# A change to a kernel

A Trainium2 kernel in raw Bass. Each change is traced through the code before it is run; then its result is given, and at the end why.

## The inputs

From the reference program:

~~~python
D_MODEL = 2048
BATCH = 1
SEQ = 256
DEPTH = 1
DEC_BATCH = 8
DEC_SEQ = 4
PAST_LEN = 2048
PAGE_SIZE = 128
GDN_HEADS = 8
GDN_DK = 128
GDN_DV = 128
GDN_CONV = 4
MLSTM_HEADS = 8
MLSTM_DK = 128
MLSTM_DV = 128
D_FF = 5632
FFN_CONV = 3
CHUNK = 64
EPS = 1e-6
GDN_QK = GDN_HEADS * GDN_DK
GDN_V = GDN_HEADS * GDN_DV
GDN_QKV = 2 * GDN_QK + GDN_V
ML_QK = MLSTM_HEADS * MLSTM_DK
ML_V = MLSTM_HEADS * MLSTM_DV
ML_QKV = 2 * ML_QK + ML_V
IN_SIZES = (GDN_QKV, GDN_V, GDN_HEADS, GDN_HEADS, ML_QKV, MLSTM_HEADS, MLSTM_HEADS, ML_V, D_MODEL, D_MODEL)
IN_COLS = sum(IN_SIZES)
kernel_name = 'hybrid_gdn_mlstm_convffn_step'
~~~

The reference program's inputs, by name, type and shape:

~~~text
x_prompt: float32 [1, 256, 2048]
x_sample: float32 [8, 4, 2048]
state_gdn_conv: float32 [1, 8, 3, 3072]
state_gdn_S: float32 [1, 8, 8, 128, 128]
state_ml_C: float32 [1, 8, 8, 128, 128]
state_ml_n: float32 [1, 8, 8, 128]
state_ml_m: float32 [1, 8, 8]
state_ffn_conv: float32 [1, 8, 2, 11264]
norm_mix_w: float32 [1, 2048]
w_in: float32 [1, 2048, 12320]
gdn_conv_w: float32 [1, 4, 3072]
gdn_A_log: float32 [1, 8]
gdn_dt_bias: float32 [1, 8]
gdn_norm_w: float32 [1, 128]
w_branch_a: float32 [1, 1024, 2048]
ml_b_i: float32 [1, 8]
ml_b_f: float32 [1, 8]
w_branch_b: float32 [1, 1024, 2048]
w_out: float32 [1, 2048, 2048]
norm_ffn_w: float32 [1, 2048]
w_up: float32 [1, 2048, 11264]
ffn_conv_w: float32 [1, 3, 11264]
w_down: float32 [1, 5632, 2048]
norm_final_w: float32 [2048]
~~~

## The kernel

This version passes the check below. Parts that the changes do not touch are left out, as marked.

~~~python
import itertools
import concourse.bass as bass
from concourse import mybir
from concourse.alu_op_type import AluOpType as ALU
from contextlib import ExitStack
P = 128
F32 = mybir.dt.float32
F32R = mybir.dt.float32r
ACT = mybir.ActivationFunctionType
EPS = 1e-6
NEG = -1e30
SIG_MIN = -40.0
# ... lines 13 to 18 left out
PREP_AT = [17 + 28 * h for h in range(8)]
SCAN_AT = [45 + 28 * h for h in range(8)]
MLSTM_AT = [274 + 14 * h for h in range(8)]
class Steps:
    def __init__(self, sem, names):
        self.sem, self.names, self.at = sem, names.split(), 0
        assert len(set(self.names)) == len(self.names)
    def done(self, name):
        assert self.names[self.at % len(self.names)] == name, (name, self.names[self.at % len(self.names)])
        self.at += 1
        return self.sem, 1
    def after(self, name, r=0):
        return self.sem, r * len(self.names) + self.names.index(name) + 1
    def before(self, r):
        return self.sem, r * len(self.names)
class Lane:
    def __init__(self, start, work):
        self.start, self.work = start, work
        self.due = next(work, None)
    def upto(self, slot):
        while self.due is not None and self.start + self.due <= slot:
            self.due = next(self.work, None)
    def finish(self):
        while self.due is not None:
            self.due = next(self.work, None)
def build(nc, a, o):
    D = a["w_in"].shape[1]
    KT = D // P
    TP = a["x_prompt"].shape[1]
    NB, L = a["x_sample"].shape[0], a["x_sample"].shape[1]
    TS = NB * L
    T = TP + TS
    CH = 128
    NCH = TP // CH
    H = a["state_gdn_S"].shape[2]
# ... lines 54 to 71 left out
    TB = T * 4
    NG = 512
# ... lines 74 to 81 left out
    w_in, w_ba, w_bb, w_out, w_up, w_down = (
# ... lines 83 to 90 left out
    CHUNKS = [4, 4, 3]
# ... lines 92 to 94 left out
    with ctx:
# ... lines 96 to 122 left out
        whi = nc.alloc_sbuf_tensor_at("w_hi", [P, 4, 4, P], F32R, offset=b_hi)
        wlo = nc.alloc_sbuf_tensor_at("w_lo", [P, 4, 4, P], F32R, offset=b_lo)
        whi2 = nc.alloc_sbuf_tensor_at("w_hi_2", [P, 4, 4, P], F32R, offset=b_zm)
        wlo2 = nc.alloc_sbuf_tensor_at("w_lo_2", [P, 4, 4, P], F32R, offset=b_zm + 4 * 4 * P * 4)
        def tiles(name, at, n, dt=F32):
# ... lines 128 to 135 left out
        x2 = tiles("x2", b_zm + 2 * H * TB, KT)
        f_hi, f_lo = tiles("f_hi", b_gq, KT, F32R), tiles("f_lo", b_gq + KT * TB, KT, F32R)
        u_hi, u_lo = tiles("u_hi", b_h, KT, F32R), tiles("u_lo", b_h + KT * TB, KT, F32R)
# ... lines 139 to 189 left out
        s1c.at = s1c.end - size_of([H, 3, T])
# ... lines 191 to 217 left out
        vn = [sy.put(f"v_new{i}", [P, P]) for i in range(2)]
# ... lines 219 to 256 left out
        ps = ctx.enter_context(nc.psum_tensor("products", [P, 4, NG], F32))
        pm = ctx.enter_context(nc.psum_tensor("mixer", [P, 4, NG], F32))
        bo, bw, bu = pm[:, 3], ps[:, 2], ps[:, 3]
        def sem(name):
            return ctx.enter_context(nc.semaphore(name))
        landed = [sem(f"unit_landed_{s}") for s in range(4)]
        hi_ready, lo_ready = sem("block_hi_ready"), sem("block_lo_ready")
        blocks, bank_free = sem("blocks_multiplied"), sem("bank_free")
# ... lines 265 to 274 left out
        st_a = Steps(sem("start_act"), " ".join(f"hi{f}" for f in range(KT)) + " "
                     + " ".join(f"sq{g} sx{g}" for g in range(4)) + " smhi0 smhi1 rln rexp smhi2 smhi3")
        st_d = Steps(sem("start_dve"), "nw " + " ".join(f"lo{f}" for f in range(KT))
                     + " sq0 sq1 sq2 sq3 cw nw2 ns old0 old1 s1 s2 diag smlo0 smlo1 smlo2 smlo3")
        st_t = Steps(sem("start_pe"), "norm " + " ".join(f"x{f}" for f in range(KT)) + " consts old r small0 small1 small2 small3")
        LEVELS = range(1, NLEV)
        old_p = Steps(sem("gdn_old_pool"), "put")
        prep_a = Steps(sem("prep_act"), "c0 c1 c2 lr si1 si2 sz d1 d2 rn1 rn2 kg0 kg1 x0a x0b kg2 psb1s psb1 xt1s "
                       + " ".join(f"xt{l - 1} psb{l}" for l in LEVELS[1:]) + " xt5 psb6")
        prep_d = Steps(sem("prep_dve"), " ".join(f"cv{t}{j}" for j in range(1, GC) for t in range(3))
                       + " d0 d1 d2 bd1 bd2 k q ke qe bv0 bv1 bv2 at1 at2 n0a n0b xt1 xt2 pt1 pt2 n1a n1b n2 xx1s xx1 "
                       + " ".join(f"n{l + 1} xx{l}" for l in LEVELS[1:-1]) + " xx5 xx6")
        prep_p = Steps(sem("prep_pool"), "la lb sq ec1 ec2 k4 kq0 kq1 x4")
        prep_t = Steps(sem("prep_pe"), "last norm tr kk kq x0 trs " + " ".join(f"p{l} xx{l}" for l in LEVELS) + " p6 xx6")
        scan_a = Steps(sem("scan_act"), "vn0 vn1 ks_s vn_s sqo rs1 rs2 hi")
        scan_d = Steps(sem("scan_dve"), "S0 R1 S1 rs go ss1 ss2 lo")
        scan_p = Steps(sem("scan_pool"), "vnm goz")
        scan_t = Steps(sem("scan_pe"), "T0 u0 k1 T1 ksS u1 trS TS oS nrm Ss1 Ss2")
        ma = Steps(sem("mlstm_act"), "d1 d2 kw0 kw1 kw2 v0 ct0 ct1 so1 so2 so3 abs cq cp hi")
        md_ = Steps(sem("mlstm_dve"), "so D0 D0b D1 Ds pt1 pt2 qw prs prm C0 np ns ns2 mx rc h ho cs1 cs2 cs3 cs4 lo")
        mp = Steps(sem("mlstm_pool"), "kv4 km cs")
        mt = Steps(sem("mlstm_pe"), "ktr vtr kq ct0 ct1 num ns den cq so cp C")
        gate_a = Steps(sem("gates_act"), "expA abs exp ln beta eG er4 er wi emt fw sw")
        gate_d = Steps(sem("gates_dve"), "smr lin mi sp g G gl1 gl2 colsA colsB colsE nbA nbB lf b c mm1 mm2 bl1 bl2 ml1 ml2 "
                       + "mnew negmx wi1 emt fw sw1 sw2 ksc4 ksc colsC colsD colsF")
        gate_t = Steps(sem("gates_pe"), "cols cols2")
        no_t, no_a = Steps(sem("n_pe"), "tr"), Steps(sem("n_act"), "s p")
        br_a = Steps(sem("branch_act"), "sa0 sa1 sb0 sb1 hi0 hi1 sa2 sa3 sb2 sb3 hi2 hi3")
        pads_zero = sem("gdn_pads_zero")
# ... lines 304 to 310 stand in the diff
        n2_d = Steps(sem("norm2_dve"), "w")
        up_t = Steps(sem("up_pe"), "old")
        up_d = Steps(sem("up_dve"), "og " + " ".join(f"g{m} gc{m}a gc{m}b" for m in range(4)) + " ov "
                     + " ".join(f"v{m} vc{m}a vc{m}b ac{m}a ac{m}b lo{m}" for m in range(4)))
        up_a = Steps(sem("up_act"), " ".join(f"g{m} sg{m}" for m in range(4)) + " "
                     + " ".join(f"v{m} hi{m}" for m in range(4)))
        up_p = Steps(sem("up_pool"), "g1 g2 v1 v2")
        dn_p = Steps(sem("down_pool"), "sel")
        dn_t, dn_a = Steps(sem("down_pe"), "tr"), Steps(sem("down_act"), "r")
        pl_t, pl_a = Steps(sem("last_p_pe"), "tr"), Steps(sem("last_p_act"), "r")
        fin_p = Steps(sem("final_pool"), " ".join(f"sq{f} add{f}" for f in range(KT - 1)) + " s4")
        y_t = Steps(sem("y_pe"), " ".join(f"t{f}" for f in range(KT - 1)) + " sum sums t15")
        y_a = Steps(sem("y_act"), "w0 ws0 " + " ".join(f"w{f} ws{f} r{f - 1}" + (" rs%d" % (f // 4 - 1) if f % 4 == 0 else "") for f in range(1, KT - 1))
                    + " r14 q qs ln exp lns exps s10 s11")
        y_d = Steps(sem("y_dve"), "w15 ws15 s00 r15 rs3 s01 ss")
        def seqs(ap, step, lo, hi):
            return ap.rearrange("p (b s) -> p b s", s=step)[:, :, lo:hi]
        def seqs3(ap, step, lo, hi):
# ... lines 329 to 337 left out
        def one(t, i):
            return t[:, bass.ds(i, 1)].rearrange("p a t -> p (a t)")
# ... lines 340 to 343 left out
        def in_four(ap):
            return ap.rearrange("p (r t) -> p r t", t=TS)
# ... lines 346 to 353 left out
        def front(eng, each, lanes, lanes_first=False):
            for slot in range(SLOTS):
                if lanes_first:
                    for lane in lanes:
                        lane.upto(slot)
                each(slot)
                if not lanes_first:
                    for lane in lanes:
                        lane.upto(slot)
            for lane in lanes:
                lane.finish()
        block = ctx.enter_context(nc.Block())
        @block.sync
        def _(sp):
            def unit(src, k, nk, n, q, s, first=False):
                if not first:
                    sp.wait_ge(lo_ready, 16 * q + 4 * s - 12)
                sp.dma_start(raw[:, s, 0:nk], src[:, k:k + nk, bass.ds(n, P)]).then_inc(landed[s], 16)
            def quad(src, n, q, k=0, first=False):
                for s in range(4):
                    unit(src, k, KT, n + s * P, q, s, first)
# ... lines 375 to 407 left out
            with sp.Fori(0, 4) as i:
                for s in range(4):
                    sp.wait_ge(lo_ready, 16 * (i + q_branch) + (4 * s - 12))
                    sp.dma_start(raw[:, s].rearrange("p (k c) n -> p k (c n)", c=2),
                                 (w_ba, w_bb)[s % 2][:, :, bass.ds(NG * i + 2 * P * (s // 2), 2 * P)]).then_inc(landed[s], 16)
            def x_group(i):
                sp.dma_start(xg[:, 0:2], xp_rows[:, :, bass.ds(i * NG, NG)]).then_inc(x_in2, 16)
                sp.dma_start(xg4[:], xs_rows[:, bass.ds(i * NG, NG)].rearrange("t (m p) -> m t p", p=P)).then_inc(x_in2, 16)
# ... lines 416 to 420 left out
            with sp.Fori(0, 4) as i:
                sp.wait_ge(*ot_t.before(i))
                x_group(i)
                quad(w_out, NG * i, i + q_out)
            q, first_group = q_ffn, 0
            old = a["state_ffn_conv"][0].rearrange("b j n -> (b j) n")
            for c, n in enumerate(CHUNKS):
                with sp.Fori(0, n) as i:
                    for half in range(2):
                        n0 = (i + first_group) * NG + half * FT * P
                        sp.wait_ge(*up_t.before(i + first_group))
                        sp.dma_start(st_rows[half * 4 * FOLD:(half + 1) * 4 * FOLD],
                                     old[:, bass.ds(n0, NG)].rearrange("r (m p) -> m r p", p=P)).then_inc(old_in, 16)
# ... lines 434 to 444 stand in the diff
                first_group += n
            yp = o["y_p"][0].rearrange("(c p) d -> p c d", p=P)
# ... lines 447 to 456 left out
            sp.wait_ge(y_out, 16 * 5)
        TAIL = CHUNKS[-1]
# ... lines 459 to 482 stand in the diff
        def group(split, q, points=(), mixer=None, stages=0, ring=4, b0=0, n=16, **tail):
            for b in range(n):
                split(q, b0 + b + ring - 1, ring, **tail)
                for at, work in points:
                    if min(at + 1, n - 1) == b:
                        work()
                for _ in range((b + 1) * stages // n - b * stages // n):
                    next(mixer, None)
            for _ in mixer or ():
                pass
        def front_bank(t):
            return ps[:, t if t < 4 else t % 2, 0:T]
# ... lines 495 to 498 left out
        def nothing(m, done):
            pass
        def repeat(eng, n, body, peel):
            with eng.Fori(0, n - 1 if peel else n) as i:
                body(i, False)
            if peel:
# ... lines 505 to 510 stand in the diff
            def done(instruction):
                made[0] += 1
                instruction.then_inc(consts, 1)
                pool.wait_ge(consts, made[0])
# ... lines 515 to 572 left out
            def prepare(h):
                x4, kq, xx, ec, g = *handed[h % 2][:2], *handed[h % 2][-2:], gq[h % 2]
                yield 0
                pool.wait_ge(*in_place("g", h))
                if h:
                    pool.wait_ge(*prep_t.after("last", h - 1))
                pool.tensor_copy(g_last[:, 0:3 * GPAD].rearrange("p (t s) -> p t s", t=3), g[:, :, TP:TP + GPAD]).then_inc(*prep_p.done("la"))
                pool.tensor_copy(g_last[:, 3 * GPAD:].rearrange("p (t b s) -> p t b s", t=3, s=GPAD),
                                 seqs3(g[:, :, GPAD + TP:], GS, L, GS)).then_inc(*prep_p.done("lb"))
                yield 5
                pool.wait_ge(*prep_a.after("si2", h))
                pool.tensor_tensor(sq[:], qkv[:, 0:2], qkv[:, 0:2], ALU.mult).then_inc(*prep_p.done("sq"))
                pool.wait_ge(grow_in, 16 * (h + 1))
                if h >= 2:
                    pool.wait_ge(*scan_d.before(h - 1))
                    pool.wait_ge(*scan_p.before(h - 1))
                pool.tensor_copy(ec[:, 0:NCH].unsqueeze(2), seqs(grow[:, 1, 0:TP], CH, CH - 1, CH)).then_inc(*prep_p.done("ec1"))
                pool.tensor_copy(ec[:, NCH:].unsqueeze(2), seqs(grow[:, 1, TP:T], L, L - 1, L)).then_inc(*prep_p.done("ec2"))
                yield 11
                pool.wait_ge(*prep_d.after("k", h))
                if h:
                    pool.wait_ge(*prep_t.after("trs", h - 1))
                pool.tensor_copy(in_four(k4[:]), fourfold(qkv[:, 1, TP:T])).then_inc(*prep_p.done("k4"))
                pool.wait_ge(*prep_d.after("qe", h))
                if h:
                    pool.wait_ge(*scan_t.after("ksS", h - 1))
                for half in range(2):
                    c0 = TP + half * NB // 2 * L
                    pool.tensor_copy(own_kq(half), kq[:, :, c0:c0 + NB // 2 * L].rearrange("p s (b l) -> p s b l", l=L))\
                        .then_inc(*prep_p.done(f"kq{half}"))
                if 2 <= h + 1 < H:
                    put_old(h + 1)
                yield 19
                pool.wait_ge(*prep_a.after("xt1s", h))
                if h >= 2:
                    pool.wait_ge(*scan_t.before(h - 1))
                if h == 1:
                    pool.wait_ge(pads_zero, 3)
                pool.tensor_copy(in_four(x4[0:TS]), fourfold(xx[0:TS, 1, TP:T])).then_inc(*prep_p.done("x4"))
# ... lines 612 to 668 left out
            g, g0 = g_ffn, 0
            for c, n in enumerate(CHUNKS):
# ... lines 671 to 679 left out
                g, g0 = g + 2 * n, g0 + n
# ... lines 681 to 700 left out
        def _(act):
# ... lines 702 to 711 left out
            def gates_rows():
# ... lines 713 to 770 left out
            def prepare(h):
# ... lines 772 to 812 left out
                if h >= 2:
                    act.wait_ge(*scan_t.before(h - 1))
# ... lines 815 to 834 left out
                    nc.scalar.activation(psb[:, 0:TP], pm[:, 2, 0:TP], ACT.Copy).then_inc(*prep_a.done(f"psb{l}"))
                yield 25
# ... lines 837 to 848 stand in the diff
                yield 6
                act.wait_ge(*scan_t.after("ksS", h))
                nc.scalar.activation(kqS[:], bu[:, 2 * P:3 * P], ACT.Copy).then_inc(*scan_a.done("ks_s"))
                yield 11
                act.wait_ge(*scan_t.after("TS", h))
                nc.scalar.activation(vn_s[:], bu[:, 3 * P:], ACT.Copy).then_inc(*scan_a.done("vn_s"))
                yield 14
                act.wait_ge(*scan_t.after("oS", h))
                act.wait_ge(*scan_d.before(h))
                nc.scalar.activation(sqo[:], bo[:, 0:T], ACT.Square).then_inc(*scan_a.done("sqo"))
                yield 15
                act.wait_ge(*scan_t.after("nrm", h))
                nc.scalar.activation(rso[:], bw[:, 0:T], ACT.Ln, bias=eps[:], scale=1.0 / P).then_inc(*scan_a.done("rs1"))
                yield 16
                act.wait_ge(*scan_a.after("rs1", h))
                nc.scalar.activation(rso[:], rso[:], ACT.Exp, scale=-0.5).then_inc(*scan_a.done("rs2"))
# ... lines 865 to 871 left out
                nc.scalar.activation(one(go_hi, h), gout[:], ACT.Copy).then_inc(*scan_a.done("hi"))
# ... lines 873 to 889 left out
            def mlstm(i):
# ... lines 891 to 931 left out
                nc.scalar.activation(one(mh_hi, i), mh[:], ACT.Copy).then_inc(*ma.done("hi"))
                yield 11
                act.wait_ge(*ma.after("cp", i))
                act.dma_start(o["p_C"][0, 0][i], cout[:]).then_inc(cs_out, 16)
                act.wait_ge(*md_.after("cs4", i))
# ... lines 937 to 943 stand in the diff
            act.wait_ge(*mp.before(H))
            act.wait_ge(cs_out, 32 * H)
# ... lines 946 to 953 left out
            with act.Fori(0, 4) as i:
                def sig(name, tile):
                    nc.scalar.activation(one(gates, tile), one(gates, tile), ACT.Sigmoid).then_inc(*br_a.done(name))
# ... lines 957 to 961 left out
                def upper(h):
                    for m in (2 * h, 2 * h + 1):
                        act.wait_ge(*br_d.after(f"s{m}", i))
                        nc.scalar.activation(one(mix_hi, 4 * i + m), mix_b[:, m], ACT.Copy).then_inc(*br_a.done(f"hi{m}"))
                group(split_hi, i + q_branch, [(-1, lambda: sigs(0)), (9, lambda: upper(0)), (9, lambda: sigs(1)), (15, lambda: upper(1))])
            for n in range(3, 7):
                split_hi(q_out, n, 8)
# ... lines 969 to 978 stand in the diff
                                         scale=wn[:, 1, bass.ds(4 * i + m, 1)]).then_inc(*ot_a.done(f"hi{m}"))
                group(split_hi, i + q_out, [(0, residual)] + column_tiles(evacuate), ring=8)
# ... lines 981 to 983 left out
            act.wait_ge(*n2_a.after("ln"))
            nc.scalar.activation(r2[:], r2[:], ACT.Exp, scale=-0.5).then_inc(*n2_a.done("exp"))
# ... lines 986 to 992 stand in the diff
                        nc.scalar.activation(dst[:, m], uu[:, m, 0:FV], ACT.Copy,
                                             scale=fcw[:, 0, bass.ds(4 * r + (m + offset), 1)]).then_inc(*up_a.done(f"{name}{m}"))
                    def gate_tap(m, done):
                        tap(ug, m, "g", 0)
                    def silu(m, done):
                        act.wait_ge(*up_d.after(f"gc{m}b", r))
                        nc.scalar.activation(ug[:, m], ug[:, m], ACT.Silu).then_inc(*up_a.done(f"sg{m}"))
                    def value_tap(m, done):
                        tap(uv, m, "v", FT)
                    def upper(m, done):
# ... lines 1003 to 1010 stand in the diff
                    act.wait_ge(lrow_out, 32 * r + 32 * H)
                    nc.scalar.activation(u_lrow[:], pm[:, 0, 0:P], ACT.Copy).then_inc(*dn_a.done("r"))
                    act.wait_ge(*dn_a.after("r", r))
                    for half in range(2):
                        n0 = first * NG + half * FT * P
                        act.dma_start(o["s_fconv"][0].rearrange("b j n -> (b j) n")[:, bass.ds(n0, NG)].rearrange("r (m p) -> m r p", p=P),
                                      u_lrow[half * 4 * FOLD:(half + 1) * 4 * FOLD]).then_inc(lrow_out, 16)
                    yield 0
                def last_rows_p():
# ... lines 1020 to 1022 left out
                    for half in range(2):
                        for row in range(FPAD):
                            act.dma_start(o["p_fconv"][0, 0][row, half * FT * P:(half + 1) * FT * P].rearrange("(t p) -> t p", p=P),
# ... lines 1026 to 1032 stand in the diff
                    def weigh(t):
                        act.wait_ge(*freed(g + 2 * n + t // 4, t % 4))
                        if t >= 4:
                            act.wait_ge(*y_t.after(f"t{t // 4 * 4 - 1}"))
                        nc.scalar.activation(yt[:, t % 4, 0:TP], x2[:, t, 0:TP], ACT.Copy, scale=wn[:, 2, t:t + 1]).then_inc(*y_a.done(f"w{t}"))
                        nc.scalar.activation(yts[:, t % 4], x2[:, t, TP:T], ACT.Copy, scale=wn[:, 2, t:t + 1]).then_inc(*y_a.done(f"ws{t}"))
                        if t:
                            rows(t - 1)
                    def rows(t):
                        act.wait_ge(*y_t.after(f"t{t}"))
                        nc.scalar.activation(y_rows[:, :, t * P:(t + 1) * P], pm[:, 2 + t % 2, 0:TP].rearrange("p (c n) -> p c n", c=2),
                                             ACT.Copy).then_inc(*y_a.done(f"r{t}"))
# ... lines 1045 to 1051 stand in the diff
                              ring=8, b0=4 * n * i, n=4 * n, tail=True)
                q, g, g0 = q + n, g + 2 * n + 4, g0 + n
            act.wait_ge(*freed(g - 1, 3))
            nc.scalar.activation(sq_l[:], x2[:, KT - 1], ACT.Square).then_inc(*y_a.done("q"))
            nc.scalar.activation(in_four(sq_l4[:]), fourfold(x2[:, KT - 1, TP:T]), ACT.Square).then_inc(*y_a.done("qs"))
            for name, src, to, ready in (("", pm[:, 0:2, 0:1].rearrange("p c n -> p (c n)"), rs[:, 0:2], "sum"), ("s", ps[:, 0, 0:1], rs[:, 2:3], "sums")):
# ... lines 1058 to 1068 left out
        def _(dve):
# ... lines 1070 to 1073 left out
            for m in range(4):
                nc.vector.tensor_copy(n_p[:, m:m + 1], eps[:]).then_inc(bank_free, 1)
            dve.wait_ge(*st_t.after("norm"))
            tc(wn[:, 0], bw[:, 0:KT]).then_inc(*st_d.done("nw"))
            for f in range(KT):
                dve.wait_ge(*st_a.after(f"hi{f}"))
                stt(h_lo[:, f], pm[:, f % 4, 0:T], wn[:, 0, f:f + 1], h_hi[:, f].bitcast(F32),
                    ALU.mult, ALU.subtract).then_inc(*st_d.done(f"lo{f}"))
                if f % 4 == 3 and f < 15:
                    dve.wait_ge(hi_ready, f // 4 + 1)
                    tt(wlo[:, f // 4], raw[:, 0, f - 3:f + 1], whi[:, f // 4].bitcast(F32), ALU.subtract).then_inc(lo_ready, 1)
# ... lines 1085 to 1091 left out
            def gates_rows():
# ... lines 1093 to 1176 left out
            def evacuate(t):
# ... lines 1178 to 1212 left out
            def weights(slot):
# ... lines 1214 to 1219 left out
            def prepare(h):
                x4, kq, qe, ke, pt, kg, bv, xx, ec = handed[h % 2]
                q_, k_, v_ = (qkv[:, t] for t in range(3))
# ... lines 1223 to 1343 left out
            def mlstm(i):
# ... lines 1345 to 1398 left out
                dve.wait_ge(*ma.after("hi", i))
# ... lines 1400 to 1405 left out
            with dve.Fori(0, 4) as i:
                def first(h, c):
                    m = 2 * h + c
                    dve.wait_ge(blocks, 16 * (i + q_branch) + (8 * h + 4))
                    dve.wait_ge(*br_a.after(f"sa{m}", i))
                    tt(mix_a[:, m], one(gates, 4 * i + m), ps[:, c, 0:T], ALU.mult).then_inc(bank_free, 1)
                def second(h, c):
                    m = 2 * h + c
                    dve.wait_ge(blocks, 16 * (i + q_branch) + (8 * h + 8))
                    dve.wait_ge(*br_a.after(f"sb{m}", i))
                    tt(mix_b[:, m], one(gates, 4 * i + m + KT), ps[:, 2 + c, 0:T], ALU.mult).then_inc(bank_free, 1)
                    dve.wait_ge(*freed(2 * i + (g_branch + h), 2 + c))
                    tt(mix_b[:, m], mix_b[:, m], mix_a[:, m], ALU.add).then_inc(*br_d.done(f"s{m}"))
                def rest(h):
                    for m in (2 * h, 2 * h + 1):
                        dve.wait_ge(*br_a.after(f"hi{m}", i))
                        tt(one(mix_lo, 4 * i + m), mix_b[:, m], one(mix_hi, 4 * i + m).bitcast(F32), ALU.subtract)\
                            .then_inc(*br_d.done(f"lo{m}"))
                points = []
                for h in range(2):
                    points += [(8 * h + 3 + k % 2 + 4 * (k // 2), lambda h=h, k=k: (first, second)[k // 2](h, k % 2)) for k in range(4)]
                    points += [(8 * h + 10, lambda h=h: rest(h))]
                group(split_lo, i + q_branch, points)
            for n in range(3, 7):
                split_lo(q_out, n, 8)
# ... lines 1431 to 1437 stand in the diff
                    dve.wait_ge(*ot_a.after(f"hi{m}", i))
                    stt(one(f_lo, 4 * i + m), one(x2, 4 * i + m), wn[:, 1, bass.ds(4 * i + m, 1)],
                        one(f_hi, 4 * i + m).bitcast(F32), ALU.mult, ALU.subtract).then_inc(*ot_d.done(f"lo{m}"))
                group(split_lo, i + q_out, column_tiles(evacuate, rest), ring=8)
# ... lines 1442 to 1446 left out
            last = nc.vector.memset(uu[:, :, 0:FPAD], 0.0)
            last.then_inc(uu_zero, 1)
# ... lines 1449 to 1455 stand in the diff
                        if half:
                            dve.wait_ge(*up_p.after("g2", r))
# ... lines 1458 to 1462 left out
                    def turned(m, n_, q_, done):
                        dve.wait_ge(blocks, 16 * (2 * i + q_) + done)
                        tt(seqs(uu[:, m, FPAD + TP:], FS, FPAD, FS), ps[:, m, TP:T].rearrange("p (b s) -> p b s", s=L),
                           r2[:, TP:T].rearrange("p (b s) -> p b s", s=L), ALU.mult).then_inc(*up_d.done(f"{n_}{m}"))
                        tt(uu[:, m, FPAD:FPAD + TP], ps[:, m, 0:TP], r2[:, 0:TP], ALU.mult).then_inc(bank_free, 1)
                    def taps(dst, m, n_, offset):
                        tile = bass.ds(4 * r + (m + offset), 1)
# ... lines 1470 to 1482 left out
                    def value(m, done):
# ... lines 1484 to 1486 left out
                    def value_taps(m, done):
                        taps(uv, m, "v", FT)
                    def gated(m, done):
# ... lines 1490 to 1494 left out
                           spaced(uv[:, m, FPAD + TP:], FS), ALU.mult).then_inc(*up_d.done(f"ac{m}b"))
                    def rest(m, done):
# ... lines 1497 to 1519 stand in the diff
            ts(yt[:, 3, 0:TP], x2[:, KT - 1, 0:TP], wn[:, 2, KT - 1:KT], None, ALU.mult).then_inc(*y_d.done("w15"))
            ts(yts[:, 3], x2[:, KT - 1, TP:T], wn[:, 2, KT - 1:KT], None, ALU.mult).then_inc(*y_d.done("ws15"))
# ... lines 1522 to 1536 left out
        def _(pe):
# ... lines 1538 to 1544 left out
            turn(bw[:, 0:KT], norm_rows[:], KT).then_inc(*st_t.done("norm"))
            def turn_x(f):
                if f % 4 == 0:
                    pe.wait_ge(x_in[f // 4], 48)
                if f >= 4:
                    pe.wait_ge(*st_d.after(f"lo{f - 4}"))
# ... lines 1551 to 1553 left out
            def product(out, w_hi, w_lo, x_hi, x_lo, start, stop):
                mm(out, w_hi, x_hi, start=start, stop=False)
                mm(out, w_hi, x_lo, start=False, stop=False)
                return mm(out, w_lo, x_hi, start=False, stop=stop)
            def gates_rows():
# ... lines 1559 to 1600 left out
            def prepare(h):
                x4, kq, qe, ke, pt, kg, bv, xx, ec = handed[h % 2]
                q_, k_, v_ = (qkv[:, t] for t in range(3))
# ... lines 1604 to 1787 left out
            def weights(slot):
# ... lines 1789 to 1792 left out
                if t == 0:
                    pe.wait_ge(*st_d.after(f"lo{4 * j + 3}"))
                for k in range(4):
                    kk = 4 * j + k
                    last = product(front_bank(t), whi[:, j, k], wlo[:, j, k], h_hi[:, kk], h_lo[:, kk], kk == 0, kk == KT - 1)
                last.then_inc(blocks, 1)
# ... lines 1799 to 1801 left out
            def column_tile(q, b0, n, bank, free, x_hi, x_lo, ring, mixer=None, stages=0, b_all=0, n_all=16, x_last=None):
                pe.wait_ge(bank_free, free)
                for j in range(n):
                    if x_last and j == n - 1:
                        pe.wait_ge(*x_last)
                    pe.wait_ge(lo_ready, 16 * q + (b0 + j + 1))
                    hi, lo = ring_slot(whi, whi2, b0 + j, ring), ring_slot(wlo, wlo2, b0 + j, ring)
                    for k in range(4):
                        kk = 4 * j + k
                        last = product(ps[:, bank, 0:T], hi[:, k], lo[:, k], x_hi[:, kk], x_lo[:, kk],
                                       kk == 0, kk == 4 * n - 1)
                    last.then_inc(blocks, 1)
# ... lines 1814 to 1816 left out
            def pe_group(q, g, x_hi, x_lo, mixer=None, stages=0, ring=4, b0=0, n=4, x_last=None, banks=4):
                for m in range(4):
                    column_tile(q, b0 + n * m, n, m % banks, 4 * g + (m + 5 - banks), x_hi, x_lo, ring, mixer, stages, n * m, 4 * n, x_last)
                for _ in mixer or ():
                    pass
            pe.wait_ge(bank_free, 4 * g_branch + 4)
# ... lines 1823 to 1826 left out
            with pe.Fori(0, 4) as i:
                for u in range(4):
                    x_hi, x_lo = ((go_hi, go_lo), (mh_hi, mh_lo))[u % 2]
                    pe.wait_ge(bank_free, 8 * i + (4 * g_branch + 2 * u + 2))
                    for j in range(4):
                        pe.wait_ge(lo_ready, 16 * (i + q_branch) + (4 * u + j + 1))
                        for k in range(4):
                            kk = 2 * j + k // 2
                            last = product(ps[:, 2 * (u % 2) + k % 2, 0:T], whi[:, j, k], wlo[:, j, k], x_hi[:, kk], x_lo[:, kk],
                                           kk == 0, kk == 7)
                        last.then_inc(blocks, 1)
            pe.wait_ge(*br_d.before(3))
# ... lines 1839 to 1845 stand in the diff
                        last = turn(pm[:, m, t0:t0 + n], xg[:, c, m * P:(m + 1) * P], n)
                    last.then_inc(*ot_t.done(f"x{m}"))
            with pe.Fori(0, 4) as i:
# ... lines 1849 to 1855 stand in the diff
            pe.wait_ge(*ot_d.before(3))
            def norm_sum():
                yield 0
                pe.wait_ge(*ot_p.before(4))
# ... lines 1860 to 1865 stand in the diff
                    yield 0
                    pe.wait_ge(old_in, 32 * r + 32)
# ... lines 1868 to 1870 left out
                def up(i, works, x_last=None):
                    pe_group(2 * i + q, 2 * i + g, f_hi, f_lo, works, 16, ring=8, x_last=x_last)
                    pe_group(2 * i + (q + 1), 2 * i + (g + 1), f_hi, f_lo, ring=8)
                if c == 0:
                    up(0, itertools.chain(norm_sum(), old_rows(g0)), ot_d.before(4))
                    pe.wait_ge(*n2_a.after("ln"))
                with pe.Fori(0, n - (c == 0)) as i:
                    k = i + (c == 0)
                    up(k, old_rows(k + g0))
                q, g, g0 = q + 2 * n, g + 2 * n, g0 + n
                def last_rows(r):
                    for _ in range(2 * n - 1):
                        yield 0
                    pe.wait_ge(*dn_p.after("sel", r))
                    pe.wait_ge(*dn_a.before(r))
                    turn(pm[:, 0, 0:P], u_out[:], P).then_inc(*dn_t.done("tr"))
                    yield 0
                def last_rows_p():
                    for _ in range(2 * n - 1):
                        yield 0
                    pe.wait_ge(*up_p.before(g0))
                    for half in range(2):
                        last = turn(pm[0:FPAD * FT, 1, half * P:(half + 1) * P], up_last[:, half].rearrange("p j t -> p (j t)"), P)
                    last.then_inc(*pl_t.done("tr"))
                    yield 0
# ... lines 1896 to 1903 stand in the diff
                            pe.wait_ge(*y_a.after(f"ws{t}"))
                        else:
                            pe.wait_ge(*y_d.after("ws15"))
                        if t >= 2:
                            pe.wait_ge(*y_a.after(f"r{t - 2}"))
                        if t >= 5 and t % 4 in (1, 2):
                            pe.wait_ge(*y_a.after(f"rs{t // 4 - 1}"))
                        bank = pm[:, 2 + t % 2]
                        for h in range(2):
                            last = turn(bank[:, h * P:(h + 1) * P], yt[:, t % 4, h * P:(h + 1) * P], P)
                        if t % 4 == 3:
                            last = turn(bank[:, TP:TP + P], yts[:].rearrange("p m t -> p (m t)"), P)
                        last.then_inc(*y_t.done(f"t{t}"))
                    SUMS = [(pm[:, 0, 0:1], slice(0, P)), (pm[:, 1, 0:1], slice(P, TP)), (ps[:, 0, 0:1], None)]
# ... lines 1918 to 1924 stand in the diff
                                    pass
                            if i == 3 and b == 4 * n - 2:
                                pe.wait_ge(*fin_p.after("s4"))
                                pe.wait_ge(*dn_a.before(11))
                                pe.wait_ge(*pl_a.after("r"))
# ... lines 1930 to 1937 stand in the diff
                    last.then_inc(*y_t.done("sum"))
                    pe.wait_ge(*y_a.after("qs"))
                    mm(SUMS[2][0], sq_l4[:], ones[:, 0:1], start=False, stop=True).then_inc(*y_t.done("sums"))
                    turn_y(KT - 1)
                q, g = q + n, g + 4
_OUTS = ["y_p", "y_s", "p_gconv", "p_S", "p_C", "p_n", "p_m", "p_fconv", "s_gconv", "s_S", "s_C", "s_n", "s_m", "s_fconv"]
def kernel(**inputs):
# ... lines 1945 to 1952 left out
    one = lambda n: (1, x[0]) + arrays[n].shape[2:]
# ... lines 1954 to 1959 left out
~~~

## The check

Each version is built for the chip and then run in the instruction-level simulator with its race detector on. The run must end, and the outputs must be finite and agree with the reference within bounds. A version can fail by a data race, a semaphore race, a deadlock, NaN or inf, wrong values, a read of memory that it has not written, or a refusal by the build. The simulator fills memory that was never written with NaN and refuses most reads of bytes that still belong to an earlier tile. The race detector takes semaphore waits and drains, with what follows from them, as order. Queue order serves between TensorE's matmuls and transposes, except in the row-tile case below; on another engine it does not order a compute instruction's write after an earlier compute instruction's read, whatever the distance. It also counts as data races, when nothing orders them, two engines on one PSUM bank and 32-partition quadrant, reads included; two matmuls from different row tiles of one tiling mode into one bank and quadrant; and two Pool instructions in which different Q7 cores both read or both write the same 16 partitions, the cores being counted from each operand's start partition. A wait on an engine's compute instruction covers its earlier compute instructions. Most reads of SBUF or PSUM bytes last written under another tensor's name are refused, padding included.

## Change 1, to the kernel above

~~~diff
--- before.py
+++ after.py
@@ -304,7 +304,8 @@
         vt_ones, qws_zero, uu_zero = sem("vt_ones_set"), sem("mlstm_pads_zero"), sem("u_pads_zero")
         br_d = Steps(sem("branch_dve"), "s0 s1 lo0 lo1 s2 s3 lo2 lo3")
         ot_t = Steps(sem("out_pe"), "xs x0 x1 x2 x3")
-        ot_a = Steps(sem("out_act"), "xs x0 x1 x2 x3 hi0 hi1 hi2 hi3")
+        ox_a = Steps(sem("out_x_act"), "xs x0 x1 x2 x3")
+        ot_a = Steps(sem("out_act"), "hi0 hi1 hi2 hi3")
         ot_d = Steps(sem("out_dve"), "lo0 lo1 lo2 lo3")
         ot_p = Steps(sem("out_pool"), "s0 a0 s1 a1 s2 a2 s3 a3")
         n2_t, n2_a = Steps(sem("norm2_pe"), "w sum"), Steps(sem("norm2_act"), "ln exp")
@@ -434,11 +435,14 @@
                         quad(w_up, n0, 2 * i + q + half)
                 q += 2 * n
                 if n == 4:
-                    with sp.Fori(0, 4) as i:
-                        quad(w_down, NG * i, i + q, 4 * first_group)
+                    for i in range(4):
+                        for s in range(4):
+                            if i == 1 and s == 0:
+                                sp.wait_ge(lo_ready, 16 * q + 8)
+                            unit(w_down, 4 * first_group, KT, NG * i + s * P, i + q, s)
                 else:
                     for u in range(KT):
-                        sp.wait_ge(lo_ready, 16 * q + (4 * u - 12 if u < 4 else n * (u - 3)))
+                        sp.wait_ge(lo_ready, 16 * q + (4 * u - 12 if u < 4 else n * (u - 3) if u > 4 else 2 * n))
                         sp.dma_start(raw[:, u % 4, 0:4 * n], w_down[:, 4 * first_group:4 * (first_group + n), u * P:(u + 1) * P])\
                             .then_inc(landed[u % 4], 16)
                 q += n
@@ -459,24 +463,28 @@
         def ring_slot(first, second, n, ring):
             n %= ring
             return first[:, n] if n < 4 else second[:, n - 4]
-        def where(n, tail, tail_next):
+        def late(n):
+            order = [(s, j) for s in range(2) for j in range(n - 1)] + [(s, n - 1) for s in range(2)]
+            return order + [(s, j) for s in range(2, 4) for j in range(n)]
+        def where(n, tail, then, first):
             if tail:
-                return n // TAIL // 4, n // TAIL % 4, n % TAIL
-            if tail_next and n >= 16:
-                dq, s, j = where(n - 16, True, False)
-                return dq + 1, s, j
+                return n // TAIL // 4, *(late(TAIL)[n] if n < 4 * TAIL else (n // TAIL % 4, n % TAIL))
+            if then and n >= 16:
+                return 1, *late(then)[n - 16]
+            if first and n < 16:
+                return 0, *late(4)[n]
             return n // 16, n % 16 // 4, n % 4
-        def split_hi(q, n, ring, tail=False, tail_next=False, slots=4):
+        def split_hi(q, n, ring, tail=False, then=0, first=False, slots=4):
             if tail and n >= KT * TAIL:
                 return
-            dq, s, j = where(n, tail, tail_next)
+            dq, s, j = where(n, tail, then, first)
             nc.scalar.wait_ge(landed[s], 16 * (q + dq + 1))
             nc.scalar.wait_ge(blocks, 16 * q + (n - ring + 1))
             nc.scalar.activation(ring_slot(whi, whi2, n, ring), raw[:, s % slots, 4 * j:4 * j + 4], ACT.Copy).then_inc(hi_ready, 1)
-        def split_lo(q, n, ring, tail=False, tail_next=False, slots=4):
+        def split_lo(q, n, ring, tail=False, then=0, first=False, slots=4):
             if tail and n >= KT * TAIL:
                 return
-            dq, s, j = where(n, tail, tail_next)
+            dq, s, j = where(n, tail, then, first)
             nc.vector.wait_ge(hi_ready, 16 * q + (n + 1))
             nc.vector.tensor_tensor(ring_slot(wlo, wlo2, n, ring), raw[:, s % slots, 4 * j:4 * j + 4],
                                     ring_slot(whi, whi2, n, ring).bitcast(F32), ALU.subtract).then_inc(lo_ready, 1)
@@ -505,6 +513,8 @@
                 body(n - 1, True)
         def column_tiles(*works, n=4):
             return [(n * m + n - 1 + k, lambda m=m, w=w: w(m, n * (m + 1))) for m in range(4) for k, w in enumerate(works)]
+        def late_tiles(work, n):
+            return [(done - 1, lambda m=m, done=done: work(m, done)) for m, done in enumerate((2 * n - 1, 2 * n, 3 * n, 4 * n))]
         @block.gpsimd
         def _(pool):
             made = [0]
@@ -837,12 +847,14 @@
                 act.wait_ge(*prep_t.after("p6", h))
                 nc.scalar.activation(xx[:, 1, 0:TP], pm[:, 1, 0:TP], ACT.Copy).then_inc(*prep_a.done("xt5"))
                 nc.scalar.activation(psb[64:P, 0:P], pm[64:P, 2, 0:P], ACT.Copy).then_inc(*prep_a.done("psb6"))
+            def scan_begins(h):
+                yield 0
+                act.wait_ge(*scan_t.after("T0", h))
+                nc.scalar.activation(vn[0][:], bw[:, 0:P], ACT.Copy).then_inc(*scan_a.done("vn0"))
             def scan(h):
-                yield 0
+                yield 1
                 act.wait_ge(ss_out, 32 * h)
                 act.dma_start(ss[:], a["state_gdn_S"][0][:, h].rearrange("b k v -> k b v")).then_inc(ss_in, 16)
-                act.wait_ge(*scan_t.after("T0", h))
-                nc.scalar.activation(vn[0][:], bw[:, 0:P], ACT.Copy).then_inc(*scan_a.done("vn0"))
                 yield 5
                 act.wait_ge(*scan_t.after("T1", h))
                 nc.scalar.activation(vn[1][:], bw[:, 2 * P:3 * P], ACT.Copy).then_inc(*scan_a.done("vn1"))
@@ -937,7 +949,8 @@
                 act.dma_start(o["s_C"][0][:, i].rearrange("b v k -> v b k"), cs[i % 2][:]).then_inc(cs_out, 16)
             def weights(slot):
                 split_hi(0, slot + 3, 4)
-            front(act, weights, [Lane(0, gates_rows())] + [Lane(PREP_AT[h], prepare(h)) for h in range(H)]
+            front(act, weights, [Lane(0, gates_rows())] + [Lane(SCAN_AT[h], scan_begins(h)) for h in range(H)]
+                  + [Lane(PREP_AT[h], prepare(h)) for h in range(H)]
                   + [Lane(SCAN_AT[h], scan(h)) for h in range(H)] + [Lane(MLSTM_AT[0] - 6, mlstm_first())]
                   + [Lane(MLSTM_AT[i], mlstm(i)) for i in range(H)])
             act.wait_ge(*md_.before(H))
@@ -969,10 +982,10 @@
             with act.Fori(0, 4) as i:
                 def residual():
                     act.wait_ge(*ot_t.after("xs", i))
-                    nc.scalar.activation(x2[:, bass.ds(4 * i, 4), TP:T], in_four(pm[:, 3, T:T + P]), ACT.Copy).then_inc(*ot_a.done("xs"))
+                    nc.scalar.activation(x2[:, bass.ds(4 * i, 4), TP:T], in_four(pm[:, 3, T:T + P]), ACT.Copy).then_inc(*ox_a.done("xs"))
                     for k in range(4):
                         act.wait_ge(*ot_t.after(f"x{k}", i))
-                        nc.scalar.activation(one(x2, 4 * i + k)[:, 0:TP], pm[:, k, 0:TP], ACT.Copy).then_inc(*ot_a.done(f"x{k}"))
+                        nc.scalar.activation(one(x2, 4 * i + k)[:, 0:TP], pm[:, k, 0:TP], ACT.Copy).then_inc(*ox_a.done(f"x{k}"))
                 def evacuate(m, done):
                     act.wait_ge(*freed(i + g_out, m))
                     nc.scalar.activation(one(f_hi, 4 * i + m), one(x2, 4 * i + m), ACT.Copy,
@@ -986,7 +999,7 @@
             nc.scalar.preload_act_table(ACT.Silu)
             q, g, g0 = q_ffn, g_ffn, 0
             for c, n in enumerate(CHUNKS):
-                def up(i, tail_next):
+                def up(i, last):
                     r = i + g0
                     def tap(dst, m, name, offset):
                         act.wait_ge(*freed(2 * i + (g + (offset > 0)), m))
@@ -1003,8 +1016,8 @@
                         act.wait_ge(*up_d.after(f"ac{m}b", r))
                         nc.scalar.activation(one(u_hi, 4 * i + m), ac[:, m % 2], ACT.Copy).then_inc(*up_a.done(f"hi{m}"))
                     group(split_hi, 2 * i + q, column_tiles(gate_tap, silu), ring=8)
-                    group(split_hi, 2 * i + (q + 1), column_tiles(value_tap, nothing, nothing, upper), ring=8, tail_next=tail_next)
-                repeat(act, n, up, n == TAIL)
+                    group(split_hi, 2 * i + (q + 1), column_tiles(value_tap, nothing, nothing, upper), ring=8, then=n if last else 0)
+                repeat(act, n, up, True)
                 q += 2 * n
                 def last_rows_ffn(r, first):
                     act.wait_ge(*dn_t.after("tr", r))
@@ -1026,7 +1039,8 @@
                                           up_lrow[row * FT:(row + 1) * FT, half]).then_inc(lrow_out, 16)
                     yield 0
                 if n == 4:
-                    with act.Fori(0, 4) as i:
+                    group(split_hi, q, (), last_rows_ffn(4 * c, g0), 0, ring=8, first=True)
+                    with act.Fori(1, 4) as i:
                         group(split_hi, i + q, (), last_rows_ffn(i + 4 * c, i + g0), 0, ring=8)
                 else:
                     nc.scalar.preload_act_table_set(EXP_LN)
@@ -1045,7 +1059,8 @@
                         if t % 4 == 3:
                             nc.scalar.activation(ys_rows[:, t // 4], pm[:, 2 + t % 2, TP:TP + P], ACT.Copy).then_inc(*y_a.done(f"rs{t // 4}"))
                     for i in range(4):
-                        points = [(n * m + n - 1, lambda t=4 * i + m: weigh(t)) for m in range(4) if 4 * i + m < KT - 1]
+                        tiles_done = (2 * n, 2 * n, 3 * n, 4 * n) if i == 0 else (n, 2 * n, 3 * n, 4 * n)
+                        points = [(done - 1, lambda t=4 * i + m: weigh(t)) for m, done in enumerate(tiles_done) if 4 * i + m < KT - 1]
                         if i == 3:
                             points.append((4 * n - 3, lambda: rows(KT - 2)))
                         group(split_hi, q, points, last_rows_ffn(4 * c + i, g0 + i) if i < n else last_rows_p(), 0,
@@ -1431,7 +1446,7 @@
             with dve.Fori(0, 4) as i:
                 def evacuate(m, done):
                     dve.wait_ge(blocks, 16 * (i + q_out) + done)
-                    dve.wait_ge(*ot_a.after(f"x{m}", i))
+                    dve.wait_ge(*ox_a.after(f"x{m}", i))
                     t = one(x2, 4 * i + m)
                     tt(t, t, ps[:, m, 0:T], ALU.add).then_inc(bank_free, 1)
                 def rest(m, done):
@@ -1449,7 +1464,7 @@
             dve.wait_ge(*n2_a.after("exp"))
             q, g0 = q_ffn, 0
             for c, n in enumerate(CHUNKS):
-                def up(i, tail_next):
+                def up(i, last):
                     r = i + g0
                     def old_rows(half, name):
                         dve.wait_ge(*up_t.after("old", r))
@@ -1497,23 +1512,24 @@
                         dve.wait_ge(*up_a.after(f"hi{m}", r))
                         tt(one(u_lo, 4 * i + m), ac[:, m % 2], one(u_hi, 4 * i + m).bitcast(F32), ALU.subtract).then_inc(*up_d.done(f"lo{m}"))
                     group(split_lo, 2 * i + q, column_tiles(gate, gate_taps), ring=8)
-                    group(split_lo, 2 * i + (q + 1), column_tiles(value, value_taps, gated, rest), ring=8, tail_next=tail_next)
-                repeat(dve, n, up, n == TAIL)
+                    group(split_lo, 2 * i + (q + 1), column_tiles(value, value_taps, gated, rest), ring=8, then=n if last else 0)
+                repeat(dve, n, up, True)
                 q += 2 * n
                 g0 += n
-                def down(q_, tile, at=0, n=4):
+                def down(q_, tile, at=0, n=4, first=False):
                     def evacuate(m, done):
                         dve.wait_ge(blocks, 16 * q_ + (at + done))
                         t = one(x2, tile + m)
                         tt(t, t, ps[:, m, 0:T], ALU.add).then_inc(bank_free, 1)
-                    return column_tiles(evacuate, n=n)
+                    return late_tiles(evacuate, n) if first else column_tiles(evacuate, n=n)
                 if n == 4:
-                    with dve.Fori(0, 4) as i:
+                    group(split_lo, q, down(q, 0, first=True), ring=8, first=True)
+                    with dve.Fori(1, 4) as i:
                         group(split_lo, i + q, down(i + q, 4 * i), ring=8)
                 else:
                     for i in range(4):
                         at = 4 * n * i
-                        group(split_lo, q, down(q, 4 * i, at, n), ring=8, b0=at, n=4 * n, tail=True)
+                        group(split_lo, q, down(q, 4 * i, at, n, i == 0), ring=8, b0=at, n=4 * n, tail=True)
                 q += n
             dve.wait_ge(*freed(g_ffn + sum(2 * n + 4 for n in CHUNKS) - 1, 3))
             dve.wait_ge(*y_t.after("t11"))
@@ -1839,7 +1855,7 @@
             pe.wait_ge(*no_a.after("p"))
             def turn_input(i):
                 pe.wait_ge(x_in2, 32 * i + 32)
-                pe.wait_ge(*ot_a.before(i))
+                pe.wait_ge(*ox_a.before(i))
                 turn(pm[:, 3, T:T + P], xg4[:], P).then_inc(*ot_t.done("xs"))
                 for m in range(4):
                     for n, t0, c in PARTS[:2]:
@@ -1849,7 +1865,7 @@
                 turn_input(i)
                 pe_group(i + q_out, i + g_out, mix_hi, mix_lo, ring=8, x_last=br_d.before(4))
             pe.wait_ge(fw_in, 16)
-            pe.wait_ge(*ot_a.before(4))
+            pe.wait_ge(*ox_a.before(4))
             for j in range(FC):
                 last = turn(pm[:, 1, j * 2 * FT:(j + 1) * 2 * FT], fw_rows[:, j], 2 * FT)
             last.then_inc(*n2_t.done("w"))
@@ -1860,6 +1876,21 @@
                 pe.wait_ge(*n2_d.after("w"))
                 mm(pm[:, 0, 0:T], ones[:], ssq[:], start=True, stop=True).then_inc(*n2_t.done("sum"))
                 yield 0
+            def down_first(q, g, n, visits, x_last):
+                for b, (m, j) in enumerate(late(n)):
+                    if j == 0:
+                        pe.wait_ge(bank_free, 4 * g + (m + 1))
+                    if j == n - 1:
+                        pe.wait_ge(*x_last)
+                    pe.wait_ge(lo_ready, 16 * q + (b + 1))
+                    hi, lo = ring_slot(whi, whi2, b, 8), ring_slot(wlo, wlo2, b, 8)
+                    for k in range(4):
+                        kk = 4 * j + k
+                        last = product(ps[:, m, 0:T], hi[:, k], lo[:, k], u_hi[:, kk], u_lo[:, kk], kk == 0, kk == 4 * n - 1)
+                    last.then_inc(blocks, 1)
+                    next(visits, None)
+                for _ in visits:
+                    pass
             q, g, g0, k0 = q_ffn, g_ffn, 0, 0
             for c, n in enumerate(CHUNKS):
                 def old_rows(r):
@@ -1896,8 +1927,9 @@
                 pe.wait_ge(*up_d.before(g0 - 1))
                 x_last = up_d.before(g0)
                 if n == 4:
-                    with pe.Fori(0, 4) as i:
-                        pe_group(i + q, i + g, u_hi, u_lo, last_rows(i + 4 * c), 16, ring=8, x_last=x_last)
+                    down_first(q, g, 4, last_rows(4 * c), x_last)
+                    with pe.Fori(1, 4) as i:
+                        pe_group(i + q, i + g, u_hi, u_lo, last_rows(i + 4 * c), 16, ring=8)
                 else:
                     def turn_y(t):
                         if t < KT - 1:
@@ -1918,7 +1950,10 @@
                     def visits(i):
                         rows = last_rows(4 * c + i) if i < n else last_rows_p()
                         for b in range(4 * n):
-                            if b % n == 1 and 4 * i + b // n > 0:
+                            if i == 0:
+                                if b in (2 * n + 1, 2 * n + 2, 3 * n + 1):
+                                    turn_y({2 * n + 1: 0, 2 * n + 2: 1, 3 * n + 1: 2}[b])
+                            elif b % n == 1:
                                 turn_y(4 * i + b // n - 1)
                             if b == n + 2:
                                 for _ in rows:
@@ -1930,8 +1965,9 @@
                                 for out, cc in SUMS:
                                     mm(out, ssq[:, cc] if cc else ssq4[:], ones[:, 0:1], start=True, stop=False)
                             yield 0
-                    for i in range(4):
-                        pe_group(q, g + i, u_hi, u_lo, visits(i), 4 * n, ring=8, b0=4 * n * i, n=n, x_last=x_last)
+                    down_first(q, g, n, visits(0), x_last)
+                    for i in range(1, 4):
+                        pe_group(q, g + i, u_hi, u_lo, visits(i), 4 * n, ring=8, b0=4 * n * i, n=n)
                     pe.wait_ge(*y_a.after("q"))
                     for out, cc in SUMS[:2]:
                         last = mm(out, sq_l[:, cc], ones[:, 0:1], start=False, stop=True)
~~~

### Trace

1. Hunks in diff order.
- Semaphores: `ot_a` is split into `ox_a` ("xs x0..x3") and `ot_a` ("hi0..hi3").
- sync: the `w_down` quads are unrolled, with an extra wait `16 * q + 8`; the tail's u = 4 now waits for `2 * n`.
- `late`, `where`, `split_hi`/`split_lo`: new block order, with `then` and `first`. `late_tiles` gives new evacuation points.
- ACT: `scan_begins` lane; `ox_a` increments; last `up` always peeled; first down quad peeled; `tiles_done`.
- DVE: `ox_a` wait, peeled `up`, peeled first down.
- PE: `ox_a` waits, `down_first`, `turn_y` times, `x_last` dropped for later groups.

2. The order by hand. `late(4)` = (0,0)(0,1)(0,2)(1,0)(1,1)(1,2)(0,3)(1,3), then (2,0..3), (3,0..3): 16 entries. Tile 0 ends at count 7, tile 1 at 8, then 12 and 16. `late(3)` = (0,0)(0,1)(1,0)(1,1)(0,2)(1,2), then six more: tile 0 ends at 5, tile 1 at 6, then 9 and 12. `late_tiles` uses `(2 * n - 1, 2 * n, 3 * n, 4 * n)`: 7, 8, 12, 16 and 5, 6, 9, 12. Both agree.

3. Do splitters and PE use one order? The last `up` value group prefetches n = 16..22 with `return 1, *late(then)[n - 16]`, entries 0..6. The first down group starts at n = 7: `first and n < 16` gives entries 7..15, and n = 16..22 falls to (1, n % 16 // 4, n % 4), the normal order of quad i = 1. The tail group takes `late(TAIL)[n]` below 12 and normal order above. PE enumerates `late(n)` with `ring_slot(..., b, 8)` and `lo_ready` 16q+b+1. All three agree. Non-last `up` bodies get `then=0`, and `repeat(..., True)` makes only body(n-1) last. The gate group passes no `then`, which is right because the value group follows it.

4. Can a raw slot be overwritten early? For n = 4, slot 0 is finished at `lo_ready` 16q+7, while the ordinary wait for the next quad is 16(q+1)-12 = 16q+4, too low. The added `sp.wait_ge(lo_ready, 16 * q + 8)` closes it. Slot 1: 16q+8, last use count 8. Slot 2: 16q+12, exact; slot 3: 16q+16, exact. Tail: u = 4 waits for 6 against last use 5; u = 5 waits 3*2 = 6 against 6; u = 6 waits for 9 against 9. The same waits order each slot's next `landed` increment after the splits that waited on the preceding value, so two transfers never fill one slot's count together. This matters because the Trainium skill's DMA page warns that two DMAs in flight on one semaphore make a threshold ambiguous.

5. Could the longer slot wait deadlock? 16q+8 needs entry 7, split at b = 0 of the down group with `blocks` 16q+0. That entry uses unit 1, issued before this wait. Entries 8..15 use units 2 and 3, also issued before it. In the tail, n = 12 is split at b = 5 and needs unit 4, whose wait for 6 is met by the prefetch. No cycle.

6. `down_first` banks. At j == 0 it waits `bank_free` 4g+m+1, the value `column_tile` uses with banks = 4 (m+5-4). Entry 3 (n = 4) opens bank 1 while bank 0 is still accumulating. The Trainium skill's PSUM page says `first_mm` clears only its own 2 KiB bank, so bank 0's sum survives. DVE reads bank 0 after count 7 while PE works in bank 1: different banks. A later opening of bank 0 waits for DVE's increment. `bank_free` increments still come in m order 0, 1, 2, 3.

7. Are `u_hi`/`u_lo` ready? `up_d.before(g0 - 1)` covers kk of j ≤ n-2. The last four kk occur at j == n-1, where `pe.wait_ge(*x_last)` stands. In DVE's code `lo{m}` follows a wait on `hi{m}`, so hi is covered. Later groups drop `x_last`, but PE has already passed it in `down_first`. DVE has split entries up to index 6 before its final `rest`, and that work needs only the up blocks; no cycle.

8. `group` timing: a point fires at b = min(at+1, n-1). For n = 4 the works fire at b = 7, 8, 12, 15 with thresholds 7, 8, 12, 16. By b = 15 the prefetch has supplied every block of the group, so count 16 is reachable. Splits at b need `blocks` 16q+b, consistent with PE.

9. Tail y work, i = 0, n = 3. ACT at b = 6 runs `weigh(0)`, then `weigh(1)` with `rows(0)`, which waits for t0. PE runs `turn_y(0)` after entry 7, needing ws0 and `lo_ready` 8, both available since ACT has split through 13. DVE frees bank 0 at b = 5 and bank 1 at b = 6, after hi 13, which ACT issued before `weigh`. t1 follows entry 8, and ws1 precedes `rows(0)` in ACT. `weigh(2)` at b = 9 needs count 9 and t1: reached. t2 follows entry 10 and needs ws2 and r0. `weigh(3)` at b = 11 calls `rows(2)` and needs t2. t3 comes at b = 1 of i = 1. The `y_a` order w0 ws0 w1 ws1 r0 w2 ws2 r1 is kept. Banks pm 2 and 3 alternate, and t2 waits for r0 before rewriting bank 2.

10. `last_rows(4 * c)` in `down_first` gets one `next` per block and turns after entry 7; in the tail, `b == n + 2` exhausts it. It writes pm bank 0 under `dn_a.before(r)`. ACT's peeled `last_rows_ffn(4 * c, g0)` uses `g0` before its increment, as the loop does. Peeling leaves each `Steps.done` cycle whole.

11. Does `ox_a` drop a needed order? `turn_input(i)` rewrites pm banks whose readers are the five copies counted by `ox_a.before(i)`. The hi copies read `x2` and `wn`, not pm. The `fw` turn into pm bank 1 likewise needs only x copies. Visible `f_hi` consumers reach it through `ot_d` lo, after `dve.wait_ge(*ot_a.after(f"hi{m}", i))`. DVE's `x2` add waits for `ox_a` x{m}, and the xs copy precedes it. Whether an omitted line names an old `ot_a` x step cannot be seen.

12. Scan lane. SCAN_AT[h] equals PREP_AT[h+1] (45, 73, ...), so vn0 now precedes ACT's `prepare(h+1)`. Could T0 depend on that prepare? ACT's own last `prepare(h)` stage is 25, three slots earlier, so psb6 is issued. T0's waits on PE are left out. The old `ss_out` wait protected `ss`, and its DMA keeps it at `yield 1`. vn0 is still written after T0, which covers PE's earlier reads of `vn[0]`. Printed scan stages end near 16 of 28, so the `vn0` name check meets its turn. The `ss` DMA is one slot later, while ACT's ks_s is at 6; no printed wait makes a loop.

13. Weighing: no fault follows from the printed lines. The riskiest new access is the DMA of quad i = 1 into raw slot 0, whose last block is now seventh; `sp.wait_ge(lo_ready, 16 * q + 8)` closes it. What remains is T0's unseen dependencies (a deadlock) and omitted `ot_a` uses. The forecast is that the version passes.

Verdict before the run: it passes the check (chance of passing: 84 in 100).

### Result

The version passed the check.

## Why change 1 passed

A near version deadlocked:

~~~text
DeadlockException: Deadlock detected!
simulate(): machine quiescent with 29 timeline(s) still parked — deadlock:
  core 0 I-11279: parked on SemWait { wait: SyncWait { sync_type: semaphore, id: 104, ant_name: Some("block_hi_ready"), wait_mode: sem_ge_imm, wait_value: Some(1006), wait_reg: None }, receive_overhead_ns: 7 }
  core 0 I-1681: parked on SemWait { wait: SyncWait { sync_type: semaphore, id: 107, ant_name: Some("bank_free"), wait_mode: sem_ge_imm, wait_value: Some(270), wait_reg: None }, receive_overhead_ns: 35 }
[cut]
~~~

From that version to this one:

~~~diff
--- before.py
+++ after.py
@@ -1951,5 +1951,8 @@
                         rows = last_rows(4 * c + i) if i < n else last_rows_p()
                         for b in range(4 * n):
-                            if b % n == 1 and 4 * i + b // n > 0:
+                            if i == 0:
+                                if b in (2 * n + 1, 2 * n + 2, 3 * n + 1):
+                                    turn_y({2 * n + 1: 0, 2 * n + 2: 1, 3 * n + 1: 2}[b])
+                            elif b % n == 1:
                                 turn_y(4 * i + b // n - 1)
                             if b == n + 2:
~~~

The delicate place is the tail chunk, n = 3, group i = 0. `late(3)` finishes tile 0 at entry 4 (five blocks) and tile 1 at entry 5 (six). ACT issues `weigh(0)` and `weigh(1)` at b = 6, after `split_hi` of block 13, which waits for 13 - 8 + 1 = 6 blocks of this group.

The near version kept `if b % n == 1 and 4 * i + b // n > 0:`, so PE called `turn_y(0)` at b = 4, after five blocks. It waits for `ws0`, ACT waits for the sixth block, and neither moves.

The message fits: `block_hi_ready` 1006 = 16 * 62 + 14 is `split_lo`'s value n + 1 for n = 13. That is likely DVE waiting for the split ACT cannot make. The waiter on `bank_free` 270 is not named; likely it wants tile 1, which DVE frees only after that split.

Now `if b in (2 * n + 1, 2 * n + 2, 3 * n + 1):` gives b = 7, 8, 10. After eight blocks the six are done, so `ws0` and `ws1` can come. `rows(0)` waits for t0, issued at b = 7. `weigh(2)` at b = 9 follows a split needing nine blocks, available after entry 8; `ws2` then serves b = 10. The cycle follows from the code's waits and in-order issue.

On a chip. No chip run of this version is shown, and a pass in the simulator leaves that open.

The trace in hindsight. The forecast was right. Step 9 decided it: it ran the group i = 0 by hand and placed `weigh(0)` and `weigh(1)` at b = 6 and the turns after entries 7, 8 and 10; the near version hung because its first turn came after entry 4, ahead of that weighing. Step 8 gave the split threshold it needs. Step 13 ranked the raw slot 0 transfer as riskiest; the near run shows the turn placement was a real danger too, though not what a run does without the slot 0 wait (not run). Step 11's doubt about an old `ot_a` x step and step 12's about T0's waits rested on left-out lines; the pass settles both for the simulator.

To carry over. When the block order of a pipelined group changes, recheck each consumer's visit index: a wait placed after k blocks must not need work that another engine issues only behind a split waiting for more than k blocks.
